# A change to a kernel

A Trainium2 kernel in Tile for eight cores. Each change is traced through the code before it is run; then its result is given, and at the end why.

## The inputs

From the reference program:

~~~python
D_MODEL = 1024
BATCH = 1
SEQ = 256
DEPTH = 2
CHUNK = 64
N_A_LAYERS = DEPTH // 2
N_B_LAYERS = DEPTH - N_A_LAYERS
HEAD_DIM = 64
SB_HEADS = D_MODEL // HEAD_DIM
SB_BLOCK = 128
SW_Q_HEADS = D_MODEL // HEAD_DIM
SW_KV_HEADS = max(1, SW_Q_HEADS // 8)
SW_WINDOW = 128
SW_WINDOW_CHUNKS = SW_WINDOW // CHUNK
ROPE_THETA = 10000.0
N_GROUPS = 4
EXPERTS_PER_GROUP = 8
TOP_K_IN_GROUP = 2
EXPERT_FF = D_MODEL // 2
RMS_EPS = 1e-6
NEG_INF = -1e30
kernel_name = "yoco_stickbreak_swa_sink_hmoe"
_drawn_inputs = setup_float32
def setup_float32(seed: int = 0) -> dict:
    key = jax.random.key(0)
    ks = jax.random.split(key, 20)
    f32 = jnp.float32
    D, NA, NB, L = D_MODEL, N_A_LAYERS, N_B_LAYERS, DEPTH
    G, Eg, F = N_GROUPS, EXPERTS_PER_GROUP, EXPERT_FF
    def nrm(k, shape, scale):
        return jax.random.normal(k, shape, f32) * scale
    def gain(k, shape):
        return 1.0 + 0.02 * jax.random.normal(k, shape, f32)
    sb_w = SB_HEADS * HEAD_DIM
    q_w = SW_Q_HEADS * HEAD_DIM
    kv_w = 2 * SW_KV_HEADS * HEAD_DIM
    return {
        "x": jax.random.normal(ks[0], (BATCH, SEQ, D), f32),
        "a_norm": gain(ks[1], (NA, D)),
        "a_w_qkv": nrm(ks[2], (NA, D, 3 * sb_w), D ** -0.5),
        "a_w_o": nrm(ks[3], (NA, sb_w, D), sb_w ** -0.5),
        "kv_norm": gain(ks[4], (D,)),
        "kv_w": nrm(ks[5], (D, kv_w), D ** -0.5),
        "b_norm": gain(ks[6], (NB, D)),
        "b_w_q": nrm(ks[7], (NB, D, q_w), D ** -0.5),
        "b_sinks": nrm(ks[8], (NB, SW_Q_HEADS), 0.5),
        "b_w_o": nrm(ks[9], (NB, q_w, D), q_w ** -0.5),
        "ffn_norm": gain(ks[10], (L, D)),
        "moe_w_group": nrm(ks[11], (L, D, G), D ** -0.5),
        "moe_b_group": nrm(ks[12], (L, G), 0.01),
        "moe_w_router": nrm(ks[13], (L, D, G, Eg), D ** -0.5),
        "moe_b_router": nrm(ks[14], (L, G, Eg), 0.01),
        "moe_w_gate": nrm(ks[15], (L, G, Eg, D, F), D ** -0.5),
        "moe_w_up": nrm(ks[16], (L, G, Eg, D, F), D ** -0.5),
        "moe_w_down": nrm(ks[17], (L, G, Eg, F, D), F ** -0.5),
        "final_norm": gain(ks[18], (D,)),
    }
def setup_float32(seed=0):
    import zlib
    import numpy as np
    out = dict(_drawn_inputs(seed))
    spreads = {}
    factors = {'kv_norm': 3.284,
     'b_norm': 7.267,
     'b_sinks': 8.0,
     'moe_b_router': 3.561,
     'final_norm': 2.909}
    for name, (base, spread) in spreads.items():
        noise = np.random.default_rng([zlib.crc32(name.encode()), seed]).standard_normal(out[name].shape)
        drawn = base * np.exp(spread * noise) if base else spread * noise
        out[name] = __import__('jax').numpy.asarray(drawn.astype(out[name].dtype))
    for name, factor in factors.items():
        out[name] = (out[name] * factor).astype(out[name].dtype)
    return out
def setup_inputs():
    return {k: jnp.asarray(v).astype(jnp.bfloat16) for k, v in setup_float32(0).items()}
~~~

## The kernel

This version passes the check below. Parts that the changes do not touch are left out, as marked.

~~~python
import numpy as np
import ml_dtypes
from concourse import mybir
import concourse.bass as bass
BF = mybir.dt.bfloat16
F32 = mybir.dt.float32
FR = mybir.dt.float32r
FH = mybir.dt.float16
ALU = mybir.AluOpType
ACT = mybir.ActivationFunctionType
AX = mybir.AxisListType
A8 = ("core_a", "core_b", "hbm")
NEG = -1.0e30
EPS = 1e-6
def input_shard_spec():
    return {
        "a_w_o": (None, A8, None),
        "b_w_o": (None, A8, None),
        "b_w_q": (None, None, A8),
        "moe_w_gate": (None, None, A8, None, None),
        "moe_w_up": (None, None, A8, None, None),
        "moe_w_down": (None, None, A8, None, None),
    }
# ... lines 24 to 28 left out
    ident = np.eye(128)
    iota1 = np.broadcast_to(np.arange(1, 33)[None, :], (128, 32))
# ... lines 31 to 37 left out
NW = 14
ENG = (mybir.EngineType.PE, mybir.EngineType.Activation, mybir.EngineType.DVE, mybir.EngineType.Pool, mybir.EngineType.SP)
TAGS = {}
# ... lines 41 to 49 left out
def kernel(tc, ins, outs):
    nc = tc.nc
    V, S, G, T = nc.vector, nc.scalar, nc.gpsimd, nc.tensor
# ... lines 53 to 56 left out
    ds = bass.ds
# ... lines 58 to 64 left out
    with contextlib.ExitStack() as st:
# ... lines 66 to 68 left out
        xp = st.enter_context(tc.sbuf_pool(name="exch", bufs=1))
        pp = st.enter_context(tc.psum_pool(name="ps", bufs=1))
        class sp:
            @staticmethod
            def tile(shape, dt, name):
                return act_pool.tile(shape, dt, name=name, tag=TAGS.get(name, name))
        def psA(shape=(128, 512), dt=F32):
            return pp.tile(list(shape), dt, name="psA", tag="A", bufs=4)
        def psB(shape=(128, 512), dt=F32):
            return pp.tile(list(shape), dt, name="psB", tag="B", bufs=2)
        def psC(shape=(128, 512), dt=F32):
            return pp.tile(list(shape), dt, name="psC", tag="C", bufs=2)
        yr1 = xp.tile([128, 8, 256], FH, name="yr1")
        xa_ = xp.tile([128, 8, 256], BF, name="xa")
        ca = [xp.tile([128, 8, 32], F32, name=f"ca{l}") for l in range(2)]
        yr_ = xp.tile([128, 8, 256], BF, name="yr")
        ys_ = xp.tile([128, 8, 256], BF, name="ys")
        xa, yr, ys, hsa, fin = [xa_] * 2, [yr_] * 3, [ys_] * 3, yr1, xa_
        hsa4 = yr1[:].rearrange("p r c -> p (r c)").rearrange("p (b r c) -> p b r c", b=2, r=8)
        rsa = xp.tile([128, 8, 4], F32, name="rsa")
        shared = [rsa, yr1, xa_, ca[0], ca[1], yr_]
        cc = st.enter_context(tc.collective(
            replica_groups=[list(range(8))], shared_outs=[t[:] for t in shared], sems=14))
        nsem = [0]
        def allgather(dst, src):
            s = cc.sems[nsem[0]]
            nsem[0] += 1
            inc = cc.remote_dma_broadcast_einops(dst, src, remote_sem=s, repeat="R p f -> S p R f")
            cc.wait_inc(s, inc, acquire=[dst])
        def alltoall(dst, src):
            s = cc.sems[nsem[0]]
            nsem[0] += 1
            inc = cc.remote_dma_broadcast_einops(dst, src, remote_sem=s, rearrange="R p S f -> S p R f")
            cc.wait_inc(s, inc, acquire=[dst])
        st.enter_context(tc.manual_schedule())
        S.preload_act_table_set("natural_log_exp_and_others")
        xt = sp.tile([128, 2, 1024], BF, name="xt")
# ... lines 106 to 108 left out
        cb = cp.tile([128, 544], BF, name="cb")
        nc.scalar.dma_start(out=cb[:, 0:160], in_=bdram[:, :])
        g8 = cp.tile([8, 128], BF, name="g8")
        nc.scalar.dma_start(out=g8[:], in_=ins["a_norm"][0].rearrange("(k c) -> k c", k=8))
        sel4 = cp.tile([4, 128], BF, name="sel4")
        nc.scalar.dma_start(out=sel4[:], in_=sdram[0:4, :])
        selh = cp.tile([2, 128], BF, name="selh")
        nc.scalar.dma_start(out=selh[:], in_=sdram[4:6, :])
        wb = wp.tile([128, 3, 8, 128], BF, name="wb", tag="w", bufs=NW)
# ... lines 118 to 120 left out
        CO = {"ident": (0, 128), "iota1": (128, 32), "mask": (160, 128), "tri32": (288, 128), "ones32": (416, 128)}
        def CF(k):
            return cf[:, 0:256] if k == "cos" else cf[:, 256:512]
        def CB(k):
            o, n = CO[k]
            return cb[:, o:o + n]
        w_qk = wp.tile([128, 2, 8, 128], FR, name="w_qk", tag="w", bufs=NW)
        w_v = wp.tile([128, 8, 128], FR, name="w_v", tag="w", bufs=NW)
        xT = wp.tile([128, 8, 256], FR, name="xT", tag="w", bufs=NW)
        wo0 = sp.tile([128, 1024], BF, name="wo0")
        nc.sync.dma_start(out=wo0[:], in_=ins["a_w_o"][0])
        g12 = cp.tile([4, 5, 256], BF, name="g12")
        bias = cp.tile([1, 2, 36], BF, name="bias")
        wrg = cp.tile([128, 2, 4, 8], BF, name="wrg")
        wrr = cp.tile([128, 2, 4, 64], BF, name="wrr")
        sink2 = cp.tile([2, 1], BF, name="sink2")
        xr = cp.tile([128, 256], BF, name="xr")
# ... lines 138 to 140 left out
        def sm(out, in_):
            small.append(lambda: nc.sync.dma_start(out=out, in_=in_))
        def router_loads(l):
            return ((wrg[:, l], ins["moe_w_group"][l].rearrange("(j p b) c -> p j (b c)", b=2, p=128)),
                    (wrr[:, l], ins["moe_w_router"][l].rearrange("(j p b) g e -> p j (b g e)", b=2, p=128)))
# ... lines 146 to 153 left out
        cf0 = cp.tile([32, 512], F32, name="cf0")
# ... lines 155 to 157 left out
        DEPTH = 4
        SYNC = mybir.DependencyInfo(mybir.DependencyClass.Sync, mybir.DependencyReason.DATA)
        def wdma(out, in_, after=()):
            i = nc.sync.dma_start(out=out, in_=in_)
            ii = getattr(i, "ins", i)
            if len(hist) >= DEPTH:
                tc.add_manual_dep(ii, hist[-DEPTH].name, SYNC, reason="pace")
            for d in after:
                tc.add_manual_dep(ii, getattr(d, "ins", d).name, SYNC, reason="gate")
            hist.append(ii)
        wt = {}
        def moe_loads(l):
            units = []
            def unit(key, shape, sl, in_):
                def go(after=()):
                    if key not in wt:
                        wt[key] = wp.tile(shape, BF, name="w%s%d%d" % key, tag="w", bufs=NW)
                    wdma(wt[key][:, sl], in_, after)
                units.append(go)
# ... lines 177 to 194 left out
        epst = cp.tile([128, 2], F32, name="epst")
# ... lines 196 to 198 left out
        vpad = sp.tile([128, 2, 2, 128], FR, name="vpad")
        G.memset(vpad[:].rearrange("p a h c -> p (a h c)").bitcast(F32), 0.0)
        ones_r = cp.tile([128, 128], FR, name="ones_r")
        G.memset(ones_r[:].bitcast(F32), 1.0)
        ntri_r = cp.tile([128, 128], FR, name="ntri_r")
        nones_r = cp.tile([128, 128], FR, name="nones_r")
        G.memset(nones_r[:].bitcast(F32), -1.0)
        G.affine_select(out=ntri_r[:], in_=nones_r[:].bitcast(F32), pattern=[[-1, 128]],
                        compare_op=ALU.is_ge, fill=0.0, base=0, channel_multiplier=1)
        G.memset(CB("mask"), 0.0)
        G.affine_select(out=CB("mask"), in_=CB("mask"), pattern=[[1, 128]], compare_op=ALU.is_gt, fill=NEG,
                        base=0, channel_multiplier=-1)
# ... lines 211 to 213 left out
        G.affine_select(out=CB("tri32")[0:32].rearrange("p (a c) -> p a c", c=32),
                        in_=CB("ones32")[0:32].rearrange("p (a c) -> p a c", c=32), pattern=[[0, 4], [1, 32]],
                        compare_op=ALU.is_gt, fill=0.0, base=0, channel_multiplier=-1)
        ident_h = cp.tile([128, 128], FH, name="ident_h")
        ident_r = cp.tile([128, 128], FR, name="ident_r")
        rot_r = cp.tile([128, 128], FR, name="rot_r")
        ident_f = cp.tile([128, 128], F32, name="ident_f")
        g4_f = cp.tile([128, 128], F32, name="g4_f")
        gps = psC((128, 8), BF)
        T.transpose(out=gps[:, 0:8], in_=g8[:], identity=CB("ident")[0:8, 0:8])
        gcol = cp.tile([128, 8], F32, name="gcol")
        V.tensor_copy(gcol[:], gps[:])
        def fill(n):
            ft = psA()
            for _ in range(n):
                T.matmul(ft[:], CB("ident"), cb[:, 0:512], start=True, stop=True)
        def late_setup():
            G.tensor_copy(ident_h[:], CB("ident"))
            G.tensor_copy(ident_f[:], CB("ident"))
        ss0 = sp.tile([128, 2], F32, name="ss0")
        junk = sp.tile([128, 1024], BF, name="junk")
        S.activation(junk[:], xt[:, 0, :], ACT.Square, accum_out=ss0[:, 0:1])
        V.scalar_tensor_tensor(junk[:], xt[:, 1, :], 1.0, xt[:, 1, :], ALU.mult, ALU.mult, accum_out=ss0[:, 1:2])
        ms0 = sp.tile([128, 2], F32, name="ms0")
        S.activation(ms0[:], ss0[:], ACT.Ln, bias=eps_c, scale=1.0 / 1024)
        rstd0 = sp.tile([128, 2], F32, name="rstd0")
# ... lines 240 to 260 left out
        dg = sp.tile([128, 2, 128], FR, name="dg")
        for a in range(2):
            V.tensor_scalar(dg[:, a, :], CB("ident"), rstd0[:, a:a + 1], None, ALU.mult)
# ... lines 264 to 266 left out
        rB = sp.tile([128, 256], F32, name="rB")
        S.copy(rB[:], rbp[:, 0:256])
        qT = sp.tile([128, 256], FR, name="qT")
# ... lines 270 to 273 left out
        kT = sp.tile([128, 256], FR, name="kT")
        V.tensor_mul(kT[:], kps[:, 0:256], rB[:])
        g32 = cp.tile([128, 32], F32, name="g32")
        vps = psA()
        def vproj(a):
            for k in range(8):
                T.matmul(vps[:, 128 * a:128 * a + 128], xT[:, k, 128 * a:128 * a + 128], w_v[:, k, :],
                         start=(k == 0), stop=(k == 7))
# ... lines 282 to 293 left out
        for h in range(2):
            lz = sp.tile([128, 384], F32, name=f"ez{h}")
# ... lines 296 to 299 left out
        for h in range(2):
            z = zp[h]
            spl = sp.tile([128, 384], FR, name=f"spl{h}")
# ... lines 303 to 314 left out
        for h in range(2):
            wT = sp.tile([128, 384], FR, name=f"wT{h}")
# ... lines 317 to 324 left out
        oh = sp.tile([128, 256], BF, name="oh")
        S.copy(oh[:], ops[:, 0:256])
        ol = sp.tile([128, 256], BF, name="ol")
        V.tensor_sub(ol[:], ops[:, 0:256], oh[:])
        V.tensor_reduce(g32[:], CB("ident").rearrange("p (a c) -> p c a", c=32), AX.X, ALU.add)
        G.tensor_scalar(g4_f[:].rearrange("p (a c) -> p a c", c=32), g32[:].unsqueeze(1).to_broadcast([128, 4, 32]),
                        1.0 / 1024, None, ALU.mult)
        def out_proj(srcs, wo, dst):
            ev = []
            for sp2 in range(4):
                yp = psA((128, 2, 256))
                for s2 in range(2):
                    s_ = 2 * sp2 + s2
                    for n, src in enumerate(srcs):
                        for j in range(4):
                            T.matmul(yp[32 * j:32 * j + 32, s2, :], src[:, 32 * s_:32 * s_ + 32],
                                     wo[:, 256 * j:256 * j + 256], start=(n == 0), stop=(n == len(srcs) - 1),
                                     tile_position=(0, 32 * j))
                if sp2 % 2 == 0:
                    ev.append(V.tensor_copy(dst[:, 2 * sp2:2 * sp2 + 2, :], yp[:]))
                else:
                    ev.append(S.copy(dst[:, 2 * sp2:2 * sp2 + 2, :], yp[:]))
            return ev[2:]
        ys1 = wp.tile([128, 8, 256], FH, name="ys1", tag="w", bufs=NW)
# ... lines 349 to 351 left out
        l1 = moe_loads(1)
        def emit(n, after=()):
            for k in range(min(n, len(l1))):
                l1.pop(0)(after if k == 0 else ())
        cf = cp.tile([128, 512], F32, name="cf")
        wqb = sp.tile([128, 8, 128], BF, name="wqb")
        kvb = wp.tile([128, 8, 256], BF, name="kvb", tag="w", bufs=NW)
        wcat = sp.tile([128, 8, 320], FH, name="wcat")
# ... lines 360 to 365 left out
        wo1 = sp.tile([128, 1024], BF, name="wo1")
        wdma(wo1[:], ins["b_w_o"][0])
        alltoall(yr1[:], ys1[:])
        gain4 = cp.tile([128, 3, 256], BF, name="gain4")
        gp2 = psB()
        T.matmul(gp2[:], sel4[:], g12[:, 0:2, :], start=True, stop=True)
        S.copy(gain4[:, 0:2, :].rearrange("p a c -> p (a c)"), gp2[:])
# ... lines 373 to 380 left out
        skc = cp.tile([128, 2], F32, name="skc")
        S.copy(skc[:, 0:1], skp[:, 0:1])
        S.mul(skc[:, 1:2], skp[:, 0:1], 8.0)
        gf = cp.tile([128, 4, 4, 2], F32, name="gf")
# ... lines 385 to 389 left out
        wr = cp.tile([128, 2, 4, 2, 36], F32, name="wr")
        biasB = cp.tile([128, 2, 36], F32, name="biasB")
# ... lines 392 to 394 left out
        def router_prep(l):
            for c0, n, src in ((0, 4, wrg), (4, 32, wrr)):
                G.tensor_tensor(wr[:, l].rearrange("p j b c -> p (j b) c")[:, :, c0:c0 + n],
                                src[:, l].rearrange("p j (b c) -> p (j b) c", b=2),
                                gf[:, l].rearrange("p j b -> p (j b)").unsqueeze(2).to_broadcast([128, 8, n]), ALU.mult)
        router_prep(0)
        G.tensor_copy(ident_r[:], CB("ident"))
# ... lines 402 to 405 left out
        hp = psC()
        T.matmul(hp[:, 0:256], CB("ident"), xr[:], start=True, stop=False, skip_group_check=True)
        for r in range(8):
            T.matmul(hp[:, 0:256], ident_h[:], yr1[:, r, :], start=False, stop=(r == 7), skip_group_check=True)
        def sumsq(hp, nm, scale=1.0):
            ssq = sp.tile([128, 1], F32, name=f"ssq{nm}")
            jk = sp.tile([128, 256], F32, name="jk")
            S.activation(jk[:], hp[:, 0:256], ACT.Square, scale=scale, accum_out=ssq[:])
            return ssq
        def rstd(ssq, nm, n=1, eps=eps_c):
            mp = psB()
            T.matmul(mp[:, 0:1], g4_f[:], ssq[:], start=True, stop=True)
            lnv = sp.tile([128, 1], F32, name=f"lnv{nm}")
            S.activation(lnv[:], mp[:, 0:1], ACT.Ln, bias=eps)
            rs = sp.tile([128, n], F32, name=f"rs{nm}")
            S.activation(rs[:], lnv[:].to_broadcast([128, n]), ACT.Exp, scale=-0.5)
            return rs
        def split_hl(h):
            hi = sp.tile([128, 256], BF, name="res_hi")
            S.copy(hi[:], h)
            lo = sp.tile([128, 256], BF, name="res_lo")
            V.tensor_sub(lo[:], h, hi[:])
            return hi, lo
        def residual(hl):
            hp = psC()
            for n, t in enumerate(hl):
                T.matmul(hp[:, 0:256], CB("ident"), t[:], start=(n == 0), stop=False, skip_group_check=True)
            return hp
        def reduce_add(yrt, hp):
            for r in range(8):
                T.matmul(hp[:, 0:256], CB("ident"), yrt[:, r, :], start=False, stop=(r == 7), skip_group_check=True)
            return hp
        def route(l, hp):
            ssq = sumsq(hp, f"r{l}")
            h = sp.tile([128, 256], F32, name=f"hr{l}")
            V.tensor_copy(h[:], hp[:, 0:256])
            tp = psC((128, 2, 128))
            T.transpose(out=tp[:, 0, :], in_=h[:, 0::2], identity=ident_f[:])
            rs = rstd(ssq, f"r{l}")
            T.transpose(out=tp[:, 1, :], in_=h[:, 1::2], identity=ident_f[:])
            hT = sp.tile([128, 2, 128], F32, name=f"xnT{l}")
            V.tensor_copy(hT[:], tp[:])
            xb = sp.tile([128, 256], BF, name=f"xb{l}")
            xbi = V.scalar_tensor_tensor(xb[:], h[:], rs[:], gain4[:, l, :], ALU.mult, ALU.mult)
            allgather(xa[l][:], xb[:])
            if l == 1:
                emit(2, [xbi])
            lp = psB()
            for j in range(4):
                for b in range(2):
                    for jj in range(4):
                        T.matmul(lp[32 * jj:32 * jj + 32, 0:36], hT[:, b, 32 * j:32 * j + 32],
                                 wr[:, l, j, b, :], start=(j == 0 and b == 0), stop=(j == 3 and b == 1),
                                 tile_position=(0, 32 * jj), skip_group_check=True)
            L = sp.tile([128, 36], F32, name=f"L{l}")
            V.scalar_tensor_tensor(L[:], lp[:, 0:36], rs[:], biasB[:, l, :], ALU.mult, ALU.add)
            ngm = sp.tile([128, 1], F32, name=f"ngm{l}")
            V.tensor_reduce(ngm[:], L[:, 0:4], AX.X, ALU.max, negate=True)
            eg = sp.tile([128, 4], F32, name=f"eg{l}")
            gs = sp.tile([128, 1], F32, name=f"gs{l}")
            S.activation(eg[:], L[:, 0:4], ACT.Exp, bias=ngm[:], accum_out=gs[:])
            rcg = sp.tile([128, 1], F32, name=f"rcg{l}")
            pen = sp.tile([128, 4], F32, name=f"pen{l}")
            V.tensor_scalar(pen[:], L[:, 0:4], ngm[:], 0.0, ALU.add, ALU.is_lt)
            lm = sp.tile([128, 4, 8], F32, name=f"lm{l}")
            V.scalar_tensor_tensor(lm[:], pen[:].unsqueeze(2).to_broadcast([128, 4, 8]), NEG,
                                   L[:, 4:36].rearrange("p (g e) -> p g e", e=8), ALU.mult, ALU.add)
            lmf = lm[:].rearrange("p g e -> p (g e)")
            m8 = sp.tile([128, 8], F32, name=f"m8{l}")
            V.max(m8[:], lmf)
            nl1 = sp.tile([128, 1], F32, name=f"nl1{l}")
            V.tensor_scalar(nl1[:], m8[:, 0:1], -1.0, None, ALU.mult)
            ee = sp.tile([128, 32], F32, name=f"ee{l}")
            S.activation(ee[:], lmf, ACT.Exp, bias=nl1[:])
            V.reciprocal(rcg[:], gs[:])
            em = sp.tile([128, 32], F32, name=f"em{l}")
            es = sp.tile([128, 1], F32, name=f"es{l}")
            V.scalar_tensor_tensor(em[:], lmf, m8[:, 1:2], ee[:], ALU.is_ge, ALU.mult, accum_out=es[:])
            cwb = sp.tile([128, 32], F32, name=f"cwb{l}")
            rce = sp.tile([128, 1], F32, name=f"rce{l}")
            V.reciprocal(rce[:], es[:])
            cwi = V.tensor_scalar(cwb[:], em[:], rce[:], rcg[:], ALU.mult, ALU.mult)
            hl = split_hl(h[:])
            fill(8)
            S.preload_act_table(ACT.Silu)
            allgather(ca[l][:], cwb[:])
            if l == 1:
                emit(48, [cwi])
            return hl, rs
        def dense(l, dst, cw, xT_, sg, hh, hT, wd_e):
            cwt = sp.tile([128, 4], F32, name=f"cwt{l}")
            V.memset(dst[:], 0.0)
            with tc.For_i(0, 2, 1) as B:
                for q in range(4):
                    p = slice(32 * q, 32 * q + 32)
                    V.tensor_copy(cwt[p, :].unsqueeze(1), cw[p, ds(B * 4 + q, 1), :])
                tr = [psA((128, 4, 128), BF) for _ in range(2)]
                for b in range(2):
                    for q in range(4):
                        T.transpose(out=tr[b][:, q, :], in_=xa[l][:, ds(B * 4 + q, 1), 128 * b:128 * b + 128],
                                    identity=CB("ident"))
                for b in range(2):
                    for q in range(4):
                        V.tensor_copy(xT_[:, b::2, 32 * q:32 * q + 32],
                                      tr[b][:, q, :].rearrange("p (j t) -> p j t", j=4))
                with tc.For_i(0, 4, 1) as e:
                    gu = [psB(), psB()]
                    for i, kind in enumerate("gu"):
                        for k in range(8):
                            T.matmul(gu[i][:], xT_[:, k, :], wt[(kind, l, k // 2)][:, ds(e, 1), k % 2, :],
                                     start=(k == 0), stop=(k == 7))
                    S.activation(sg[:], gu[0][:], ACT.Silu)
                    V.scalar_tensor_tensor(hh[:], sg[:], cwt[:, ds(e, 1)], gu[1][:], ALU.mult, ALU.mult)
                    htp = psA((128, 4, 128), BF)
                    for f in range(4):
                        T.transpose(out=htp[:, f, :], in_=hh[:, 128 * f:128 * f + 128], identity=CB("ident"))
                    V.tensor_copy(hT[:], htp[:])
                    yp = [psA() for _ in range(4)]
                    for f in range(4):
                        V.tensor_copy(wd_e[:].unsqueeze(1), wt[("d", l, f)][:, ds(e, 1), :])
                        for q in range(4):
                            for j in range(4):
                                T.matmul(yp[q][32 * j:32 * j + 32, 0:256], hT[:, f, 32 * q:32 * q + 32],
                                         wd_e[:, 256 * j:256 * j + 256],
                                         start=(f == 0), stop=(f == 3), tile_position=(0, 32 * j))
                    for q in range(4):
                        d = dst[:, ds(B * 4 + q, 1), :]
                        V.tensor_add(d, yp[q][:, 0:256].unsqueeze(1), d)
        def moe(l, dst, hl):
            cav = ca[l][:].rearrange("p r (g e) -> p r g e", e=8)
            cw = sp.tile([128, 8, 4], F32, name=f"cw{l}")
            V.tensor_copy(cw[:].unsqueeze(3), cav[:, :, :, ds(pid_v, 1)])
            mk = sp.tile([128, 8, 4], BF, name=f"mk{l}")
            V.tensor_scalar(mk[:], cw[:], 0.0, None, ALU.is_gt)
            pps = psC()
            T.matmul(pps[:, 0:32], CB("tri32"), mk[:].rearrange("p r e -> p (r e)"), start=True, stop=False,
                     skip_group_check=True)
            for r in range(7):
# ... lines 544 to 546 left out
            pm = sp.tile([128, 32], BF, name=f"pm{l}")
            V.scalar_tensor_tensor(pm[:], pps[:, 0:32], 1.0, mk[:].rearrange("p r e -> p (r e)"), ALU.add, ALU.mult)
            P = sp.tile([128, 8, 128], BF, name=f"P{l}")
            Pe = P[:].rearrange("p r (e c) -> p (r e) c", c=32)
            pmx = sp.tile([128, 1], F32, name=f"pmx{l}")
            xgT = sp.tile([128, 8, 128], BF, name=f"xgT{l}")
            pw = sp.tile([32, 8, 128], BF, name=f"pw{l}")
            pwT = sp.tile([128, 8, 32], BF, name=f"pwT{l}")
            sg = sp.tile([128, 512], F32, name=f"sg{l}")
            hh = sp.tile([128, 512], BF, name=f"hh{l}")
            hT = sp.tile([128, 4, 128], BF, name=f"hT{l}")
            ye = sp.tile([128, 1024], BF, name=f"ye{l}")
            big = sp.tile([1, 1], mybir.dt.int32, name=f"big{l}")
            regs = []
            def rnd():
                for q in range(2):
                    V.tensor_tensor(Pe[:, 16 * q:16 * q + 16],
                                    pm[:, 16 * q:16 * q + 16].unsqueeze(2).to_broadcast([128, 16, 32]),
                                    CB("iota1").unsqueeze(1).to_broadcast([128, 16, 32]), ALU.is_equal)
                xg = [psA((128, 2, 128)) for _ in range(4)]
                for r in range(8):
                    for b in range(2):
# ... lines 569 to 582 left out
                gp_, up_ = psB(), psB()
                def ffn_in(kind, dstp, c0, c1):
                    for k in range(8):
                        t = wt[(kind, l, k // 2)]
                        for e in range(4):
                            T.matmul(dstp[32 * e:32 * e + 32, c0:c1], xgT[:, k, 32 * e:32 * e + 32],
                                     t[:, e, k % 2, c0:c1], start=(k == 0 and c0 == 0), stop=(k == 7),
                                     tile_position=(0, 32 * e), skip_group_check=True)
# ... lines 591 to 596 left out
                tpp = psC((128, 768), BF)
                pwp = tpp[:, 0:256].rearrange("p (r t) -> p r t", t=32)
                htp = tpp[:, 256:768].rearrange("p (f c) -> p f c", c=128)
                for r in range(8):
                    T.transpose(out=pwp[:, r, :], in_=pw[:, r, :], identity=CB("ident")[0:32, 0:32])
                V.tensor_copy(pwT[:], pwp)
                for q in range(2):
                    c = slice(256 * q, 256 * q + 256)
                    ffn_in("u", up_, 256 * q, 256 * q + 256)
                    V.tensor_mul(hh[:, c], sg[:, c], up_[:, c])
                for q in range(2):
                    for f in (2 * q, 2 * q + 1):
                        T.transpose(out=htp[:, f, :], in_=hh[:, 128 * f:128 * f + 128], identity=CB("ident"))
                    V.tensor_copy(hT[:, 2 * q:2 * q + 2, :], htp[:, 2 * q:2 * q + 2, :])
                regs.append(nc.values_load(big[:], engines=ENG, min_val=0, max_val=256))
                yps = [psB(), psB()]
                for f in range(4):
                    t = wt[("d", l, f)]
                    for q in range(2):
                        for e in range(4):
                            T.matmul(yps[q][32 * e:32 * e + 32, :], hT[:, f, 32 * e:32 * e + 32],
                                     t[:, e, 512 * q:512 * q + 512], start=(f == 0), stop=(f == 3),
                                     tile_position=(0, 32 * e))
                V.tensor_copy(ye[:, 0:512], yps[0][:])
                S.copy(ye[:, 512:1024], yps[1][:])
                ev = []
                for sp2 in range(4):
                    yp = psA((128, 2, 256))
                    for s2 in range(2):
                        for j in range(4):
                            T.matmul(yp[32 * j:32 * j + 32, s2, :], pwT[:, 2 * sp2 + s2, :],
                                     ye[:, 256 * j:256 * j + 256], start=True, stop=True, tile_position=(0, 32 * j))
                    d = dst[:, 2 * sp2:2 * sp2 + 2, :]
                    if sp2 % 2 == 0:
                        ev.append(V.tensor_copy(d, yp[:]))
                    else:
                        ev.append(S.copy(d, yp[:]))
                return ev[2:]
# ... lines 635 to 638 left out
            S.preload_act_table_set("natural_log_exp_and_others")
            return ev, hp
        hl0, rs0 = route(0, hp)
        eps0 = cp.tile([128, 1], F32, name="eps0")
        V.scalar_tensor_tensor(eps0[:], rs0[:], EPS, rs0[:], ALU.mult, ALU.mult)
        e3, hp = moe(0, ys[0], hl0)
        alltoall(yr[0][:], ys[0][:])
        emit(7, e3)
        wq_r, wk_r, vw_r = wcat[:, :, 0:128], wcat[:, :, 128:256], wcat[:, :, 256:320]
        gk = gf[:, 3].rearrange("p j b -> p (j b)").unsqueeze(2).to_broadcast([128, 8, 64])
        kvh = sp.tile([128, 8, 2, 64], BF, name="kvh")
# ... lines 650 to 654 left out
        qbd = sp.tile([128, 4, 2, 64], FR, name="qbd")
        G.memset(qbd[:].rearrange("p a h c -> p (a h c)").bitcast(F32), 0.0)
        hp = reduce_add(yr[0], hp)
        ssq = sumsq(hp, "a1", rs0[:])
        h1 = sp.tile([128, 256], FH, name="h1")
        V.tensor_scalar(h1[:], hp[:, 0:256], rs0[:], None, ALU.mult)
        tp = psC((128, 2, 128), FH)
        T.transpose(out=tp[:, 0, :], in_=h1[:, 0::2], identity=ident_h[:])
        T.transpose(out=tp[:, 1, :], in_=h1[:, 1::2], identity=ident_h[:])
        rs1 = rstd(ssq, "a1", 4, eps0[:])
        hsT = sp.tile([128, 2, 128], FH, name="hsT")
# ... lines 666 to 671 left out
        hl1 = split_hl(hp[:, 0:256])
        router_prep(1)
        def hblk(k):
            j, b = k % 4, k // 4
            return hsa4[:, b, :, 32 * j:32 * j + 32]
        def kmap(k):
            return 2 * (k % 4) + k // 4
        dg1 = sp.tile([32, 8, 32], FR, name="dg1")
        V.tensor_tensor(dg1[:], ident_f[0:32, 0:32].unsqueeze(1).to_broadcast([32, 8, 32]),
                        rsa[0:32, :, 0:1].to_broadcast([32, 8, 32]), ALU.mult)
        def proj(o, w_, bh):
            m = w_.shape[-1]
            for k in range(4 * bh, 4 * bh + 4):
                T.matmul(o[0:m, 0:256], w_[:, kmap(k), :], hblk(k), start=(k == 0), stop=(k == 7))
# ... lines 686 to 690 left out
        rB1 = sp.tile([128, 256], F32, name="rB1")
# ... lines 692 to 697 left out
        sps = psB((128, 4, 128))
        V.memset(sps[:, 0, 64:128], NEG)
        def rope(pt, nm):
            t1 = sp.tile([128, 256], FR, name=f"rt1{nm}")
            V.tensor_mul(t1[:], pt[:, 0:256], CF("cos"))
            t2 = sp.tile([128, 256], FR, name=f"rt2{nm}")
            V.tensor_mul(t2[:], pt[:, 0:256], CF("sin"))
            return t1, t2
# ... lines 706 to 710 left out
        kr = sp.tile([128, 256], FR, name="kr")
# ... lines 712 to 720 left out
        vT = sp.tile([64, 256], BF, name="vT")
        V.tensor_mul(vT[:], v1p[0:64, 0:256], rB1[0:64, :])
        WIN = [0, 0, 64, 128]
        for c in range(4):
            n = 64 if c == 0 else 128
            T.matmul(sps[:, c, 0:n], qbd[:, c].rearrange("p h q -> p (h q)"), kr[:, WIN[c]:WIN[c] + n],
# ... lines 727 to 730 left out
        v1 = sp.tile([128, 3, 64], BF, name="v1")
        S.copy(v1[:], vtp[:])
        mx = sp.tile([128, 4], F32, name="mx")
        ngm = sp.tile([128, 4], F32, name="ngm1")
        p1 = sp.tile([128, 4, 128], BF, name="p1")
        rsum = sp.tile([128, 4], F32, name="rsum")
        esk = sp.tile([128, 4], F32, name="esk")
        den = sp.tile([128, 4], F32, name="den")
        rden = sp.tile([128, 4], F32, name="rden")
        pn = sp.tile([128, 4, 128], BF, name="pn")
        pTp = psC((128, 4, 128), BF)
        pT = sp.tile([128, 4, 128], BF, name="pT")
        for g in range(2):
            c2 = slice(2 * g, 2 * g + 2)
            V.tensor_reduce(mx[:, c2], sps[:, c2, :], AX.X, ALU.max)
            V.tensor_scalar(ngm[:, c2], mx[:, c2], skc[:, 1:2], -0.125, ALU.max, ALU.mult)
            S.activation(esk[:, c2], ngm[:, c2], ACT.Exp, bias=skc[:, 0:1])
            for c in (2 * g, 2 * g + 1):
                S.activation(p1[:, c, :], sps[:, c, :], ACT.Exp, bias=ngm[:, c:c + 1], scale=0.125,
# ... lines 750 to 767 left out
        oT1 = sp.tile([128, 256], BF, name="oT1")
        S.copy(oT1[:], o1p[:, 0:256])
        e5 = out_proj([oT1], wo1, ys[1])
        alltoall(yr[1][:], ys[1][:])
        emit(7, e5)
        hp = residual(hl1)
        fill(5)
        hp = reduce_add(yr[1], hp)
        hl2, _ = route(1, hp)
        _, hp = moe(1, ys[2], hl2)
        alltoall(yr[2][:], ys[2][:])
        hp = reduce_add(yr[2], hp)
        rs2 = rstd(sumsq(hp, "f"), "f")
        fo_ = sp.tile([128, 256], BF, name="fo")
        V.scalar_tensor_tensor(fo_[:], hp[:, 0:256], rs2[:], gain4[:, 2, :], ALU.mult, ALU.mult)
        allgather(fin[:], fo_[:])
# ... lines 784 to 788 left out
~~~

## The check

Each version is built for the chip and then run in the instruction-level simulator with its race detector on. The run must end, and the outputs must be finite and agree with the reference within bounds. A version can fail by a data race, a semaphore race, a deadlock, NaN or inf, wrong values, a read of memory that it has not written, or a refusal by the build. The simulator fills memory that was never written with NaN and refuses most reads of bytes that still belong to an earlier tile. Tile gives a tile its slot at its first write; tiles of one tag take their slots in the order in which the code first writes them, while other ready work may be reordered; a deadlock over slots is found when the kernel is built. The race detector takes semaphore waits and drains, with what follows from them, as order. Queue order serves between TensorE's matmuls and transposes, except in the row-tile case below; on another engine it does not order a compute instruction's write after an earlier compute instruction's read, whatever the distance. It also counts as data races, when nothing orders them, two engines on one PSUM bank and 32-partition quadrant, reads included; two matmuls from different row tiles of one tiling mode into one bank and quadrant; and two Pool instructions in which different Q7 cores both read or both write the same 16 partitions, the cores being counted from each operand's start partition. A wait on an engine's compute instruction covers its earlier compute instructions. Most reads of SBUF or PSUM bytes last written under another tensor's name are refused, padding included.

## Change 1, to the kernel above

~~~diff
--- before.py
+++ after.py
@@ -81,14 +81,14 @@
         yr1 = xp.tile([128, 8, 256], FH, name="yr1")
         xa_ = xp.tile([128, 8, 256], BF, name="xa")
         ca = [xp.tile([128, 8, 32], F32, name=f"ca{l}") for l in range(2)]
-        yr_ = xp.tile([128, 8, 256], BF, name="yr")
-        ys_ = xp.tile([128, 8, 256], BF, name="ys")
+        yr_ = xp.tile([128, 2, 8, 128], BF, name="yr")
+        ys_ = xp.tile([128, 2, 8, 128], BF, name="ys")
         xa, yr, ys, hsa, fin = [xa_] * 2, [yr_] * 3, [ys_] * 3, yr1, xa_
         hsa4 = yr1[:].rearrange("p r c -> p (r c)").rearrange("p (b r c) -> p b r c", b=2, r=8)
         rsa = xp.tile([128, 8, 4], F32, name="rsa")
         shared = [rsa, yr1, xa_, ca[0], ca[1], yr_]
         cc = st.enter_context(tc.collective(
-            replica_groups=[list(range(8))], shared_outs=[t[:] for t in shared], sems=14))
+            replica_groups=[list(range(8))], shared_outs=[t[:] for t in shared], sems=16))
         nsem = [0]
         def allgather(dst, src):
             s = cc.sems[nsem[0]]
@@ -366,6 +366,7 @@
         wo1 = sp.tile([128, 1024], BF, name="wo1")
         wdma(wo1[:], ins["b_w_o"][0])
         alltoall(yr1[:], ys1[:])
+        emit(1)
         gain4 = cp.tile([128, 3, 256], BF, name="gain4")
         gp2 = psB()
         T.matmul(gp2[:], sel4[:], g12[:, 0:2, :], start=True, stop=True)
@@ -403,18 +404,37 @@
         id_v = CB("ident").rearrange("p (h s i) -> p h s i", s=2, i=32)
         G.tensor_scalar(rot_v[:, :, 0, :], id_v[:, :, 1, :], -1.0, None, ALU.mult)
         G.tensor_copy(rot_v[:, :, 1, :], id_v[:, :, 0, :])
-        hp = psC()
-        T.matmul(hp[:, 0:256], CB("ident"), xr[:], start=True, stop=False, skip_group_check=True)
-        for r in range(8):
-            T.matmul(hp[:, 0:256], ident_h[:], yr1[:, r, :], start=False, stop=(r == 7), skip_group_check=True)
-        def sumsq(hp, nm, scale=1.0):
-            ssq = sp.tile([128, 1], F32, name=f"ssq{nm}")
+        hp = [psC((128, 128)) for _ in range(2)]
+        for b in range(2):
+            c = slice(128 * b, 128 * b + 128)
+            T.matmul(hp[b][:], CB("ident"), xr[:, c], start=True, stop=False, skip_group_check=True)
+        for b in range(2):
+            c = slice(128 * b, 128 * b + 128)
+            for r in range(8):
+                T.matmul(hp[b][:], ident_h[:], yr1[:, r, c], start=False, stop=(r == 7), skip_group_check=True)
+        def load_h(dst, hp, nm, scale=None):
+            ssq = sp.tile([128, 2], F32, name=f"ssq{nm}")
             jk = sp.tile([128, 256], F32, name="jk")
-            S.activation(jk[:], hp[:, 0:256], ACT.Square, scale=scale, accum_out=ssq[:])
+            def cp_(b):
+                c = slice(128 * b, 128 * b + 128)
+                if scale is None:
+                    V.tensor_copy(dst[:, c], hp[b][:])
+                else:
+                    V.tensor_scalar(dst[:, c], hp[b][:], scale, None, ALU.mult)
+            def sq(b):
+                S.activation(jk[:, 128 * b:128 * b + 128], hp[b][:], ACT.Square,
+                             scale=1.0 if scale is None else scale, accum_out=ssq[:, b:b + 1])
+            if dst is not None:
+                cp_(0)
+            sq(0)
+            sq(1)
+            if dst is not None:
+                cp_(1)
             return ssq
         def rstd(ssq, nm, n=1, eps=eps_c):
             mp = psB()
-            T.matmul(mp[:, 0:1], g4_f[:], ssq[:], start=True, stop=True)
+            for b in range(2):
+                T.matmul(mp[:, 0:1], g4_f[:], ssq[:, b:b + 1], start=(b == 0), stop=(b == 1))
             lnv = sp.tile([128, 1], F32, name=f"lnv{nm}")
             S.activation(lnv[:], mp[:, 0:1], ACT.Ln, bias=eps)
             rs = sp.tile([128, n], F32, name=f"rs{nm}")
@@ -422,24 +442,28 @@
             return rs
         def split_hl(h):
             hi = sp.tile([128, 256], BF, name="res_hi")
-            S.copy(hi[:], h)
             lo = sp.tile([128, 256], BF, name="res_lo")
-            V.tensor_sub(lo[:], h, hi[:])
+            for h_, c in h:
+                S.copy(hi[:, c], h_)
+                V.tensor_sub(lo[:, c], h_, hi[:, c])
             return hi, lo
         def residual(hl):
-            hp = psC()
-            for n, t in enumerate(hl):
-                T.matmul(hp[:, 0:256], CB("ident"), t[:], start=(n == 0), stop=False, skip_group_check=True)
+            hp = [psC((128, 128)) for _ in range(2)]
+            for b in range(2):
+                for n, t in enumerate(hl):
+                    T.matmul(hp[b][:], CB("ident"), t[:, 128 * b:128 * b + 128], start=(n == 0), stop=False,
+                             skip_group_check=True)
             return hp
         def reduce_add(yrt, hp):
-            for r in range(8):
-                T.matmul(hp[:, 0:256], CB("ident"), yrt[:, r, :], start=False, stop=(r == 7), skip_group_check=True)
+            for b in range(2):
+                for r in range(8):
+                    T.matmul(hp[b][:], CB("ident"), yrt[:, b, r, :], start=False, stop=(r == 7),
+                             skip_group_check=True)
             return hp
         def route(l, hp):
-            ssq = sumsq(hp, f"r{l}")
             h = sp.tile([128, 256], F32, name=f"hr{l}")
-            V.tensor_copy(h[:], hp[:, 0:256])
-            tp = psC((128, 2, 128))
+            ssq = load_h(h, hp, f"r{l}")
+            tp = psB((128, 2, 128))
             T.transpose(out=tp[:, 0, :], in_=h[:, 0::2], identity=ident_f[:])
             rs = rstd(ssq, f"r{l}")
             T.transpose(out=tp[:, 1, :], in_=h[:, 1::2], identity=ident_f[:])
@@ -485,13 +509,27 @@
             rce = sp.tile([128, 1], F32, name=f"rce{l}")
             V.reciprocal(rce[:], es[:])
             cwi = V.tensor_scalar(cwb[:], em[:], rce[:], rcg[:], ALU.mult, ALU.mult)
-            hl = split_hl(h[:])
+            hl = split_hl([(h[:], slice(0, 256))])
             fill(8)
             S.preload_act_table(ACT.Silu)
             allgather(ca[l][:], cwb[:])
             if l == 1:
                 emit(48, [cwi])
             return hl, rs
+        def spread(ops_, yrt, dst):
+            ev = []
+            for b in range(2):
+                for q in range(2):
+                    yp = psA((128, 4, 128))
+                    for s4 in range(4):
+                        for j in range(4):
+                            lhsT, rhs = ops_(4 * q + s4, b, j)
+                            T.matmul(yp[32 * j:32 * j + 32, s4, :], lhsT, rhs, start=True, stop=True,
+                                     tile_position=(0, 32 * j))
+                    ev.append((V.tensor_copy if q == 0 else S.copy)(dst[:, b, 4 * q:4 * q + 4, :], yp[:]))
+                if yrt is not None:
+                    alltoall(yrt[:, b], dst[:, b])
+            return ev[2:]
         def dense(l, dst, cw, xT_, sg, hh, hT, wd_e):
             cwt = sp.tile([128, 4], F32, name=f"cwt{l}")
             V.memset(dst[:], 0.0)
@@ -529,14 +567,15 @@
                                          wd_e[:, 256 * j:256 * j + 256],
                                          start=(f == 0), stop=(f == 3), tile_position=(0, 32 * j))
                     for q in range(4):
-                        d = dst[:, ds(B * 4 + q, 1), :]
-                        V.tensor_add(d, yp[q][:, 0:256].unsqueeze(1), d)
-        def moe(l, dst, hl):
+                        d = dst[:, :, ds(B * 4 + q, 1), :]
+                        V.tensor_add(d, yp[q][:, 0:256].rearrange("p (b c) -> p b c", b=2).unsqueeze(2), d)
+        def moe(l, yrt, dst, hl):
             cav = ca[l][:].rearrange("p r (g e) -> p r g e", e=8)
             cw = sp.tile([128, 8, 4], F32, name=f"cw{l}")
             V.tensor_copy(cw[:].unsqueeze(3), cav[:, :, :, ds(pid_v, 1)])
             mk = sp.tile([128, 8, 4], BF, name=f"mk{l}")
             V.tensor_scalar(mk[:], cw[:], 0.0, None, ALU.is_gt)
+            fill(3)
             pps = psC()
             T.matmul(pps[:, 0:32], CB("tri32"), mk[:].rearrange("p r e -> p (r e)"), start=True, stop=False,
                      skip_group_check=True)
@@ -559,10 +598,11 @@
             big = sp.tile([1, 1], mybir.dt.int32, name=f"big{l}")
             regs = []
             def rnd():
-                for q in range(2):
-                    V.tensor_tensor(Pe[:, 16 * q:16 * q + 16],
-                                    pm[:, 16 * q:16 * q + 16].unsqueeze(2).to_broadcast([128, 16, 32]),
-                                    CB("iota1").unsqueeze(1).to_broadcast([128, 16, 32]), ALU.is_equal)
+                fill(2)
+                for q in range(4):
+                    (G if q == 3 else V).tensor_tensor(
+                        Pe[:, 8 * q:8 * q + 8], pm[:, 8 * q:8 * q + 8].unsqueeze(2).to_broadcast([128, 8, 32]),
+                        CB("iota1").unsqueeze(1).to_broadcast([128, 8, 32]), ALU.is_equal)
                 xg = [psA((128, 2, 128)) for _ in range(4)]
                 for r in range(8):
                     for b in range(2):
@@ -580,13 +620,13 @@
                     else:
                         S.copy(xgT[:, 2 * j:2 * j + 2, :], xg[j][:])
                 V.tensor_reduce(big[:], mxp[0:1, 0:128], AX.X, ALU.max)
-                gp_, up_ = psB(), psB()
+                gp_, up_ = psB(), [psB(), psA()]
                 def ffn_in(kind, dstp, c0, c1):
                     for k in range(8):
                         t = wt[(kind, l, k // 2)]
                         for e in range(4):
                             T.matmul(dstp[32 * e:32 * e + 32, c0:c1], xgT[:, k, 32 * e:32 * e + 32],
-                                     t[:, e, k % 2, c0:c1], start=(k == 0 and c0 == 0), stop=(k == 7),
+                                     t[:, e, k % 2, c0:c1], start=(k == 0), stop=(k == 7),
                                      tile_position=(0, 32 * e), skip_group_check=True)
                 G.tensor_tensor(pw[:].rearrange("p r (e c) -> p (r e) c", c=32), Pe[0:32],
                                   cw[0:32].rearrange("p r e -> p (r e)").unsqueeze(2).to_broadcast([32, 32, 32]),
@@ -594,56 +634,48 @@
                 ffn_in("g", gp_, 0, 512)
                 S.activation(sg[:, 0:256], gp_[:, 0:256], ACT.Silu)
                 S.activation(sg[:, 256:512], gp_[:, 256:512], ACT.Silu)
-                tpp = psC((128, 768), BF)
-                pwp = tpp[:, 0:256].rearrange("p (r t) -> p r t", t=32)
-                htp = tpp[:, 256:768].rearrange("p (f c) -> p f c", c=128)
+                pwp = psC((128, 8, 32), BF)
                 for r in range(8):
                     T.transpose(out=pwp[:, r, :], in_=pw[:, r, :], identity=CB("ident")[0:32, 0:32])
-                V.tensor_copy(pwT[:], pwp)
+                V.tensor_copy(pwT[:], pwp[:])
                 for q in range(2):
                     c = slice(256 * q, 256 * q + 256)
-                    ffn_in("u", up_, 256 * q, 256 * q + 256)
-                    V.tensor_mul(hh[:, c], sg[:, c], up_[:, c])
+                    ffn_in("u", up_[q], 256 * q, 256 * q + 256)
+                    V.tensor_mul(hh[:, c], sg[:, c], up_[q][:, c])
                 for q in range(2):
-                    for f in (2 * q, 2 * q + 1):
-                        T.transpose(out=htp[:, f, :], in_=hh[:, 128 * f:128 * f + 128], identity=CB("ident"))
-                    V.tensor_copy(hT[:, 2 * q:2 * q + 2, :], htp[:, 2 * q:2 * q + 2, :])
+                    htp = psC((128, 2, 128), BF)
+                    for f in range(2):
+                        T.transpose(out=htp[:, f, :], in_=hh[:, 128 * (2 * q + f):128 * (2 * q + f) + 128],
+                                    identity=CB("ident"))
+                    (S.copy if q == 0 else V.tensor_copy)(hT[:, 2 * q:2 * q + 2, :], htp[:])
                 regs.append(nc.values_load(big[:], engines=ENG, min_val=0, max_val=256))
                 yps = [psB(), psB()]
-                for f in range(4):
+                order = [(f, q) for f in range(4) for q in range(2)] if l == 0 else \
+                    [(f, q) for q in range(2) for f in range(4)]
+                for f, q in order:
                     t = wt[("d", l, f)]
-                    for q in range(2):
-                        for e in range(4):
-                            T.matmul(yps[q][32 * e:32 * e + 32, :], hT[:, f, 32 * e:32 * e + 32],
-                                     t[:, e, 512 * q:512 * q + 512], start=(f == 0), stop=(f == 3),
-                                     tile_position=(0, 32 * e))
+                    for e in range(4):
+                        T.matmul(yps[q][32 * e:32 * e + 32, :], hT[:, f, 32 * e:32 * e + 32],
+                                 t[:, e, :].rearrange("p (j b c) -> p b j c", b=2, c=128)[:, q],
+                                 start=(f == 0), stop=(f == 3), tile_position=(0, 32 * e))
                 V.tensor_copy(ye[:, 0:512], yps[0][:])
                 S.copy(ye[:, 512:1024], yps[1][:])
-                ev = []
-                for sp2 in range(4):
-                    yp = psA((128, 2, 256))
-                    for s2 in range(2):
-                        for j in range(4):
-                            T.matmul(yp[32 * j:32 * j + 32, s2, :], pwT[:, 2 * sp2 + s2, :],
-                                     ye[:, 256 * j:256 * j + 256], start=True, stop=True, tile_position=(0, 32 * j))
-                    d = dst[:, 2 * sp2:2 * sp2 + 2, :]
-                    if sp2 % 2 == 0:
-                        ev.append(V.tensor_copy(d, yp[:]))
-                    else:
-                        ev.append(S.copy(d, yp[:]))
-                return ev[2:]
+                return spread(lambda s_, b, j: (pwT[:, s_, :], ye[:, 512 * b + 128 * j:512 * b + 128 * j + 128]),
+                              None, dst)
             ev = rnd()
             hp = residual(hl)
             with tc.If(regs[0] > 32):
                 dense(l, dst, cw, xgT, sg, hh, hT, ye)
+            for b in range(2):
+                alltoall(yrt[:, b], dst[:, b])
             S.preload_act_table_set("natural_log_exp_and_others")
             return ev, hp
         hl0, rs0 = route(0, hp)
         eps0 = cp.tile([128, 1], F32, name="eps0")
         V.scalar_tensor_tensor(eps0[:], rs0[:], EPS, rs0[:], ALU.mult, ALU.mult)
-        e3, hp = moe(0, ys[0], hl0)
-        alltoall(yr[0][:], ys[0][:])
-        emit(7, e3)
+        e3, hp = moe(0, yr[0], ys[0], hl0)
+        emit(6, e3)
+        fill(4)
         wq_r, wk_r, vw_r = wcat[:, :, 0:128], wcat[:, :, 128:256], wcat[:, :, 256:320]
         gk = gf[:, 3].rearrange("p j b -> p (j b)").unsqueeze(2).to_broadcast([128, 8, 64])
         kvh = sp.tile([128, 8, 2, 64], BF, name="kvh")
@@ -655,10 +687,9 @@
         qbd = sp.tile([128, 4, 2, 64], FR, name="qbd")
         G.memset(qbd[:].rearrange("p a h c -> p (a h c)").bitcast(F32), 0.0)
         hp = reduce_add(yr[0], hp)
-        ssq = sumsq(hp, "a1", rs0[:])
         h1 = sp.tile([128, 256], FH, name="h1")
-        V.tensor_scalar(h1[:], hp[:, 0:256], rs0[:], None, ALU.mult)
-        tp = psC((128, 2, 128), FH)
+        ssq = load_h(h1, hp, "a1", rs0[:])
+        tp = psB((128, 2, 128), FH)
         T.transpose(out=tp[:, 0, :], in_=h1[:, 0::2], identity=ident_h[:])
         T.transpose(out=tp[:, 1, :], in_=h1[:, 1::2], identity=ident_h[:])
         rs1 = rstd(ssq, "a1", 4, eps0[:])
@@ -669,7 +700,7 @@
         e4 = V.tensor_copy(hsT[:, 1, :], tp[:, 1, :])
         allgather(hsa4[:, 1], hsT[:, 1, :])
         emit(18, [e4])
-        hl1 = split_hl(hp[:, 0:256])
+        hl1 = split_hl([(hp[b][:], slice(128 * b, 128 * b + 128)) for b in range(2)])
         router_prep(1)
         def hblk(k):
             j, b = k % 4, k // 4
@@ -695,8 +726,8 @@
         proj(qp, wq_r, 0)
         proj(kp, wk_r, 1)
         proj(qp, wq_r, 1)
-        sps = psB((128, 4, 128))
-        V.memset(sps[:, 0, 64:128], NEG)
+        sps = [psB((128, 2, 128)) for _ in range(2)]
+        V.memset(sps[0][:, 0, 64:128], NEG)
         def rope(pt, nm):
             t1 = sp.tile([128, 256], FR, name=f"rt1{nm}")
             V.tensor_mul(t1[:], pt[:, 0:256], CF("cos"))
@@ -723,7 +754,7 @@
         WIN = [0, 0, 64, 128]
         for c in range(4):
             n = 64 if c == 0 else 128
-            T.matmul(sps[:, c, 0:n], qbd[:, c].rearrange("p h q -> p (h q)"), kr[:, WIN[c]:WIN[c] + n],
+            T.matmul(sps[c // 2][:, c % 2, 0:n], qbd[:, c].rearrange("p h q -> p (h q)"), kr[:, WIN[c]:WIN[c] + n],
                      start=True, stop=True)
         vtp = psC((128, 3, 64), BF)
         for wi, w0 in enumerate((0, 64, 128)):
@@ -742,11 +773,11 @@
         pT = sp.tile([128, 4, 128], BF, name="pT")
         for g in range(2):
             c2 = slice(2 * g, 2 * g + 2)
-            V.tensor_reduce(mx[:, c2], sps[:, c2, :], AX.X, ALU.max)
+            V.tensor_reduce(mx[:, c2], sps[g][:], AX.X, ALU.max)
             V.tensor_scalar(ngm[:, c2], mx[:, c2], skc[:, 1:2], -0.125, ALU.max, ALU.mult)
             S.activation(esk[:, c2], ngm[:, c2], ACT.Exp, bias=skc[:, 0:1])
             for c in (2 * g, 2 * g + 1):
-                S.activation(p1[:, c, :], sps[:, c, :], ACT.Exp, bias=ngm[:, c:c + 1], scale=0.125,
+                S.activation(p1[:, c, :], sps[g][:, c % 2, :], ACT.Exp, bias=ngm[:, c:c + 1], scale=0.125,
                              accum_out=rsum[:, c:c + 1])
         fill(5)
         for g in range(2):
@@ -767,20 +798,23 @@
                          pT[:, c, 64 * h:64 * h + 64], start=True, stop=True, tile_position=(0, 64 * h))
         oT1 = sp.tile([128, 256], BF, name="oT1")
         S.copy(oT1[:], o1p[:, 0:256])
-        e5 = out_proj([oT1], wo1, ys[1])
-        alltoall(yr[1][:], ys[1][:])
+        e5 = spread(lambda s_, b, j: (oT1[:, 32 * s_:32 * s_ + 32],
+                                      wo1[:, 256 * j + 128 * b:256 * j + 128 * b + 128]), yr[1], ys[1])
         emit(7, e5)
         hp = residual(hl1)
         fill(5)
         hp = reduce_add(yr[1], hp)
         hl2, _ = route(1, hp)
-        _, hp = moe(1, ys[2], hl2)
-        alltoall(yr[2][:], ys[2][:])
+        _, hp = moe(1, yr[2], ys[2], hl2)
+        fill(5)
         hp = reduce_add(yr[2], hp)
-        rs2 = rstd(sumsq(hp, "f"), "f")
+        rs2 = rstd(load_h(None, hp, "f"), "f")
         fo_ = sp.tile([128, 256], BF, name="fo")
-        V.scalar_tensor_tensor(fo_[:], hp[:, 0:256], rs2[:], gain4[:, 2, :], ALU.mult, ALU.mult)
-        allgather(fin[:], fo_[:])
+        for p in (slice(0, 64), slice(64, 128)):
+            for b in range(2):
+                c = slice(128 * b, 128 * b + 128)
+                V.scalar_tensor_tensor(fo_[p, c], hp[b][p, :], rs2[p, :], gain4[p, 2, c], ALU.mult, ALU.mult)
+            allgather(fin[p], fo_[p])
         ov = outs[0][0].rearrange("(r t) (j c) -> j t r c", r=8, j=4)
         for j in range(4):
             e = nc.sync if j % 2 == 0 else nc.scalar
~~~

### Trace

1. Hunks in order.
 - `yr_` and `ys_` become [128, 2, 8, 128] with the same bytes; `sems=14` becomes 16.
 - `emit(1)` is added after the first `alltoall`: one layer-1 weight DMA, tag "w".
 - `hp` becomes two psC tiles (128, 128). `sumsq` becomes `load_h`, and `ssq` becomes [128, 2]. `rstd` uses two matmuls. `split_hl`, `residual` and `reduce_add` go per half. `tp` moves from tag C to tag B.
 - `spread` is new: psA tiles (128, 4, 128), with an optional `alltoall` per half.
 - `dense` gets a 4-D destination. `moe` takes `yrt`, and `fill(3)` is added.
 - `rnd`: `fill(2)`, four `is_equal` pieces with the last on Pool, `up_` split over tags B and A, `pwp` and two `htp` on C, a new column order in `ye`, then `spread`.
 - Two `alltoall` calls follow the `If`; `emit(7, e3)` becomes `emit(6, e3)`; `fill(4)` is added.
 - `h1` goes through `load_h`, and `hl1` comes from two halves.
 - `sps` becomes two psB tiles.
 - The second output projection uses `spread`; the final norm and `fin` gather go in two partition halves.

2. Are 16 semaphores enough? Each call takes `cc.sems[nsem[0]]` once. Printed calls after the change: `yr1` 1; `xa`/`ca` for layer 0, 2; `yr[0]` 2; `hsa4[:, 1]` 1; `yr[1]` 2; `xa`/`ca` for layer 1, 2; `yr[2]` 2; `fin` 2. That is 14. `hsa4[:, 0]` and `rsa` must be gathered in unprinted lines, giving 16, indices 0 to 15. The old count was 10 printed plus 2, or 12 of 14, so the growth of 4 fits if nothing else is hidden. No semaphore is used twice, so no increment can satisfy a foreign wait.

3. Layout. Before, partition 32j+t, slot s held columns 256j..256j+255. In `spread` for the second attention the rhs is `wo1[:, 256 * j + 128 * b:...+128]`, put at `dst[:, b, s]`: column 256j+128b+c. The receiver runs `yrt[:, b, r, :]` into `hp[b]`, and the residual feeds columns 128b.. of `t`. These agree. For MoE, `yps[q]` takes `"p (j b c) -> p b j c"` at index q, so `ye` column 512q+128j+c is source column 256j+128q+c; `spread` reads `512 * b + 128 * j`. First (b=0, j=0): 0..127. Last (b=1, j=3): 896..1023, source 896..1023. Middle (b=0, j=2): 256..383, source 512..639, as wanted. The rhs is [128, 4, 128] against a 512-wide output; `gp2` already pairs a flat output with a 3-D rhs. `dense` keeps `ye` as `wd_e` in natural order and splits `yp` with `(b c)`; both operands of the add are [128, 2, 1, 128]. The layout holds.

4. Remote overwrite: can another core write `yr_` while this one still reads it? `yr[1]` half 0 leaves a core only after its attention, which needs every core's `hsT`. `h1[:, 0::2]` spans both halves, so each sender had finished both `reduce_add` loops. `yr[2]` leaves after the `xa`/`ca` gathers of layer 1, which follow the `yr[1]` sums. `fin` overwrites `xa_` only after `rs2`, which needs both halves of `yr[2]` from all cores, sent after the `If` and so after every `xa` read. Inside `spread`, half 1 of `ys_` is disjoint from the half being sent. Every core sends half 0 before waiting for half 0, so the interposed wait cannot cycle.

5. Tag "w", 14 slots, at `emit(1)`. Live candidates: twelve layer-0 tiles, `ys1`, `kvb`. That is 14, apparently full. Does the new DMA wait for layer-0 weights that are freed only later? `alltoall(yr1[:], ys1[:])` is the line just above, and `ys1` has no later accessor in print, so its slot frees when the send ends. `wb`, `w_qk`, `w_v` and `xT` are dead by then. 12 + `kvb` + 1 = 14. The wait is on an operation earlier in program order, so no cycle. The unit list is partly left out (moe_loads); 1+6 equals the former 7, so later units fall on the same gates.

6. Tag C, two slots. In `route(0)` both hold `hp`. The only intervening C tile used to be `tp`, now on B. `pps` needs `hp[0]` freed, whose last reads are in `load_h`. In `rnd`, `pwp`, `htp`, `htp`: the second `htp` waits for the `pwT` copy, already issued. `residual` then takes both slots; `dense` uses only A and B, so `hp` can stay live across the `If`. After `reduce_add`, `tp` and `mp` use B, and `split_hl` is the last printed reader of `hp` before attention. `residual(hl1)` comes after `pTp` and `vtp` are consumed. Lines 666-671 are unprinted and are not counted on.

7. Tags A and B. Route: `tp`, `mp`, `lp`; `lp` is first written after the `hT` copy, the last read of `tp`. `rnd`: `gp_` and `up_[0]` on B; `yps` wait on the SiLU reads and the first `hh` product, both earlier. `up_[1]` on A follows four `xg`, all copied to `xgT` before. `sps[0]` gets its slot at the memset and `sps[1]` at matmul c=2; reads of both end in the score loop. No chain points forward.

8. PSUM bits and banks. `up_[1]` writes columns 256..511 of its own bank with `start=(k == 0)`; each e clears only its own 32-partition quadrant, as the Trainium skill gives for the zero region. The old `c0 == 0` term existed for the shared bank and is no longer needed. `hp[0]` and `hp[1]` are separate banks, so both may start. `spread` groups each use start and stop on a single matmul and never add. All tile positions in the changed lines have row 0, so no different row tiles meet there. In `sps[0]`, the memset of columns 64..127 survives, since `start` clears bits and not data. `cp_(0)` on VectorE and `sq(0)` on ScalarE read one bank; both touch one tensor, and same-bank pairs of two engines within a tensor are serialized. `V.tensor_sub` and `S.copy` in `split_hl` are also ordered by `hi`.

9. Norm. Each `accum_out=ssq[:, b:b + 1]` covers 128 columns; `rstd` accumulates both through `g4_f`. Both columns are written on all four uses, including `load_h(None, hp, "f")`, where the scale is 1.0. The `"a1"` scale is `rs0[:]` for both square and copy. No unwritten byte is read.

10. Pool `is_equal` on `Pe[:, 24:32]`: `P`, `pm` and `iota1` are SBUF bf16, all starting at partition 0. The next Pool instruction works from `Pe[0:32]`, also at 0, so each core keeps its partitions. VectorE writes groups 0..23, disjoint. Whether the builder accepts this compare on Pool the Trainium skill does not say; it describes ordinary elementwise `tensor_tensor` there.

11. Final gather: `fo_[p, c]`, `hp[b][p, :]`, `rs2[p, :]`, `gain4[p, 2, c]` all start at partition 0 or 64, the same quadrant within each instruction. `fin[p]` is [64, 8, 256] against `fo_[p]` [64, 256], and the two halves use semaphores 14 and 15. The output loop's reads rest on the two acquires, which together cover all 128 partitions.

12. Weighing: no fault was found in print. The riskiest new access is the early layer-1 weight write into a full "w" tag, closed by `alltoall(yr1[:], ys1[:])` standing before `emit(1)`. Next are the exact semaphore count of 16 and the Pool compare. The forecast is a pass.

Verdict before the run: it passes the check (chance of passing: 83 in 100).

### Result

The version was refused by the build.

~~~text
AssertionError: tensor_tensor on nc.gpsimd: is_equal with in0 dt.bfloat16, in1 dt.bfloat16 and out dt.bfloat16 has no Pool-engine datapath: with a floating-point out the Pool engine runs only pow, or add, subtract and mult on floating-point inputs (neuron-cc: NCC_IBIR766 "the Pool engine only supports pow/add/subtract/mult for float TensorTensor", or NCC_IXCG966 / NCC_IXCG083 when in0 is a 32- or 64-bit integer); use nc.vector.tensor_tensor
~~~

## Trying a fix

Step 10 of the trace already named this open point, whether the build accepts the compare on Pool. The message settles it: `is_equal` with bfloat16 `in0`, `in1` and `out` has no Pool datapath. It comes from `(G if q == 3 else V).tensor_tensor` in `rnd`, writing `Pe[:, 24:32]`. The piece must go to VectorE.

~~~diff
--- before.py
+++ after.py
@@ -601,5 +601,5 @@
                 fill(2)
                 for q in range(4):
-                    (G if q == 3 else V).tensor_tensor(
+                    V.tensor_tensor(
                         Pe[:, 8 * q:8 * q + 8], pm[:, 8 * q:8 * q + 8].unsqueeze(2).to_broadcast([128, 8, 32]),
                         CB("iota1").unsqueeze(1).to_broadcast([128, 8, 32]), ALU.is_equal)
~~~

All four pieces of `Pe` are then written by VectorE, which already ran this compare over the same tiles in the passing version. The patch adds no tile, semaphore or count. The printed Pool `tensor_tensor` calls use `ALU.mult`, which the message permits. The risk is a second fault hidden by the refusal: slots of tags C and "w", the count of 16 semaphores, or the 4-D operands of `dense`. The trace found none of these broken. Chance of passing: 80 in 100.

The patched version passed the check.

The pass confirms that the refused compare was the fault that stopped this version. The patch cures it for the check and gives up Pool's quarter of the `Pe` comparison; the patched version was not run on a chip. The forecast's "printed Pool `tensor_tensor` calls use `ALU.mult`" is too wide: only `router_prep` shows its operation, and that of the `pw` call stands in a left-out line. No run tested the other hunks alone.

## Why change 1 failed

The rule that decides the case comes from the builder's message: with a floating-point output, Pool's `tensor_tensor` runs only pow, or add, subtract and mult on floating-point inputs. A compare is outside that list, whichever partitions or columns it covers. Before the change this loop called `V.tensor_tensor` for both of its pieces, so the rule never applied to it.

On a chip. The build refuses this version, so no program exists and nothing reaches a chip.

The trace in hindsight. Step 10 stood at the right line and did not settle it. It checked memory, dtype and start partition and left the operation itself open, and step 12 still forecast a pass, ranking the compare behind the "w" tag and next to the semaphore count.

The kernel before the change gave a warning. The printed Pool `tensor_tensor` whose operation shows, in `router_prep`, is `ALU.mult`, while each printed `is_equal`, `is_ge`, `is_gt` or `is_lt` in a two-operand or scalar arithmetic call is on `V`. On Pool, `is_ge` and `is_gt` appear in print only as `compare_op` of `affine_select`, another instruction. That showed a pairing without precedent in print; the refusal itself rests on the builder's rule.

The recount of step 2 stands, 10 printed calls before and 14 after, with two inferred. The patched version keeps the remaining hunks, so its run does not contradict the other closures. Step 4 speaks of an interposed wait between the two halves, but `cc.wait_inc` there only declares a coming count and executes nothing, so its conclusion holds for a simpler reason.

To carry over. When a change moves part of a VectorE `tensor_tensor` to Pool, check the ALU operation together with the input and output dtypes: with a floating-point output the build accepts only pow, or add, subtract and mult on floating-point inputs, so a bf16 `is_equal` is refused.
